# A change to a kernel

A Trainium2 kernel in raw Bass. Each change is traced through the code before it is run; then its result is given, and at the end why.

## The inputs

From the reference program:

~~~python
D_MODEL = 1024
BATCH = 1
SEQ = 256
DEPTH = 4
DEC_BATCH = 8
DEC_SEQ = 1
PAST_LEN = 256
PAGE_SIZE = 128
N_MIXERS = 3
N_RET_LAYERS = (DEPTH + 2) // 3
N_POOL_LAYERS = (DEPTH + 1) // 3
N_ATT_LAYERS = DEPTH // 3
RET_HEADS = 4
RET_DK = D_MODEL // RET_HEADS
RET_DV = 2 * D_MODEL // RET_HEADS
RET_CHUNK = 128
RET_IN = 2 * RET_HEADS * RET_DK + 2 * RET_HEADS * RET_DV
POOL_WINDOWS = (2, 4, 8, 16)
POOL_GROUPS = len(POOL_WINDOWS)
POOL_GW = D_MODEL // POOL_GROUPS
POOL_PREV = max(POOL_WINDOWS) - 1
ATT_GROUPS = ((128, 1), (512, 4), (2048, 16))
ATT_HEADS = 16
ATT_DH = D_MODEL // ATT_HEADS
ATT_IN = len(ATT_GROUPS) * 3 * ATT_HEADS * ATT_DH
FFN_HIDDEN = ((8 * D_MODEL + 3 * 256 - 1) // (3 * 256)) * 256
NORM_EPS = 1e-6
GN_EPS = 1e-5
NEG_INF = -1e30
kernel_name = 'hybrid_retention_pool_dilated_decoder_step'
_drawn_inputs = setup_inputs
def setup_inputs(seed: int = 0) -> dict:
    key = jax.random.key(seed)
    ks = jax.random.split(key, 16)
    d = D_MODEL
    def nrm(k, shape, scale=1.0):
        return jax.random.normal(k, shape, jnp.float32) * scale
    wb = [min(w, PAST_LEN) for (w, _) in ATT_GROUPS]
    return {
        'x_prompt': nrm(ks[0], (BATCH, SEQ, d)),
        'x_sample': nrm(ks[1], (DEC_BATCH, DEC_SEQ, d)),
        'state_ret': nrm(ks[2], (N_RET_LAYERS, DEC_BATCH, RET_HEADS, RET_DK, RET_DV)),
        'state_pool': nrm(ks[3], (N_POOL_LAYERS, DEC_BATCH, POOL_PREV, d)),
        'cache_kv_g0': nrm(ks[4], (N_ATT_LAYERS, DEC_BATCH, wb[0], 2, ATT_HEADS, ATT_DH)),
        'cache_kv_g1': nrm(ks[5], (N_ATT_LAYERS, DEC_BATCH, wb[1], 2, ATT_HEADS, ATT_DH)),
        'cache_kv_g2': nrm(ks[6], (N_ATT_LAYERS, DEC_BATCH, wb[2], 2, ATT_HEADS, ATT_DH)),
        'norm_gains': 1.0 + nrm(ks[7], (DEPTH, 4, d), 0.05),
        'w_in_ret': nrm(ks[8], (N_RET_LAYERS, d, RET_IN), d ** -0.5),
        'w_out_ret': nrm(ks[9], (N_RET_LAYERS, RET_HEADS * RET_DV, d), (RET_HEADS * RET_DV) ** -0.5),
        'w_grp_pool': nrm(ks[10], (N_POOL_LAYERS, POOL_GROUPS, POOL_GW, POOL_GW), POOL_GW ** -0.5),
        'scale_pool': 1.0 + nrm(ks[11], (N_POOL_LAYERS, d), 0.1),
        'w_in_attn': nrm(ks[12], (N_ATT_LAYERS, d, ATT_IN), d ** -0.5),
        'w_out_attn': nrm(ks[13], (N_ATT_LAYERS, d, d), d ** -0.5),
        'w_ffn_in': nrm(ks[14], (DEPTH, d, 2 * FFN_HIDDEN), d ** -0.5),
        'w_ffn_out': nrm(ks[15], (DEPTH, FFN_HIDDEN, d), FFN_HIDDEN ** -0.5),
    }
def setup_inputs(seed=0):
    import zlib
    import numpy as np
    out = dict(_drawn_inputs(seed))
    spreads = {}
    factors = {}
    for name, (base, spread) in spreads.items():
        noise = np.random.default_rng([zlib.crc32(name.encode()), seed]).standard_normal(out[name].shape)
        drawn = base * np.exp(spread * noise) if base else spread * noise
        out[name] = __import__('jax').numpy.asarray(drawn.astype(out[name].dtype))
    for name, factor in factors.items():
        out[name] = (out[name] * factor).astype(out[name].dtype)
    return out
~~~

## The kernel

This version passes the check below. Parts that the changes do not touch are left out, as marked.

~~~python
from contextlib import ExitStack
import numpy as np
import concourse.bass as bass
from concourse import mybir
F32 = mybir.dt.float32
F32R = mybir.dt.float32r
ALU = mybir.AluOpType
ACT = mybir.ActivationFunctionType
AX = mybir.AxisListType
P = 128
D = 1024
SEQ = 256
DECB = 8
T = SEQ + DECB
KD = D // P
DEPTH = 4
FFN = 2816
KF = FFN // P
# ... lines 19 to 21 left out
WINDOWS = (2, 4, 8, 16)
PREV = 15
EPS_RMS, EPS_GN = 1e-6, 1e-5
GAMMA = [1.0 - 2.0 ** (-5 - h) for h in range(RH)]
UC = 256
UMAX = 8 * UC
RAW = 3
SPL = 3
ST = 5
FO_K = ((0, 6), (6, 11), (11, 17), (17, 22))
N_SUB = 2 * DEPTH
# ... lines 33 to 35 left out
def shape_tables():
# ... lines 37 to 41 left out
    lg = np.log1p(-np.exp2(-5.0 - np.arange(RH)))
    n = np.arange(P)
    ret = np.zeros((P, RET_TAB), np.float32)
    for h in range(RH):
        d = n[None, :] - n[:, None]
        ret[:, h * P:(h + 1) * P] = np.where(d >= 0, np.exp(np.maximum(d, 0) * lg[h]), 0.0) / 16.0
        ret[:, (RH + h) * P:(RH + h + 1) * P] = (np.exp((n + 1.0) * lg[h]) / 16.0)[None, :]
# ... lines 49 to 59 stand in the diff
    for c in range(2):
        for g, (w, dil) in enumerate(GROUPS):
            q = (c * P + n)[:, None]
            j = np.arange((c + 1) * P)[None, :]
# ... lines 64 to 83 left out
def trunk(nc, io):
    (x_prompt, x_sample, state_ret, state_pool, cache0, cache1, cache2, gains_d, w_in_ret, w_out_ret,
     w_grp, scale_pool, w_in_attn, w_out_attn, w_ffn_in, w_ffn_out, t_base, t_ret, t_pool, t_att,
     y_prompt, y_sample, ret_p, ret_s, pool_p, pool_s, kv0_p, kv0_s, kv1_p, kv1_s, kv2_p, kv2_s) = io
# ... lines 88 to 91 left out
    where = {}
    for sub in range(N_SUB):
        lay = sub // 2
# ... lines 95 to 128 left out
    size = [int(np.prod(u.shape[1:])) for u in units]
    on_pool = []
    for sub in range(N_SUB):
# ... lines 132 to 138 stand in the diff
    npair = 0
    for sub in range(N_SUB):
        pair_at[sub, "in"] = npair
        if sub % 2:
            npair += KF
# ... lines 144 to 150 left out
    POOL_SUB, ATT_SUB = 2, 4
    def out_end(sub):
        return where[sub + 1, "in"] if sub + 1 < N_SUB else NU
    def x_at(sub, k):
        return 5 * sub + (1, 2, 3, 3, 4, 4, 5, 5)[k]
    def gn_cols(h, late=False):
        if h < RH - 1:
# ... lines 158 to 164 stand in the diff
            return stack.enter_context(nc.sbuf_tensor(name, shape, dt))
        def sem(name):
            return ctx.enter_context(nc.semaphore(name))
        acc = ctx.enter_context(nc.psum_tensor("acc", [P, 4, 512], F32))
        mix = ctx.enter_context(nc.psum_tensor("mix", [P, 4, 512], F32))
        raw = sb("raw", [P, RAW, UMAX])
        w_hi = sb("w_hi", [P, SPL, UMAX], F32R)
        w_lo = sb("w_lo", [P, SPL, UMAX], F32R)
# ... lines 173 to 182 stand in the diff
        warm = sb("warm", [P, 1])
        ident, ones = tbase[:, 0:P], tbase[:, P:2 * P]
        eps_rms, eps_gn = tbase[:, 2 * P:2 * P + 1], tbase[:, 2 * P + 1:2 * P + 2]
        with ExitStack() as s:
            h_hi = sb("h_hi", [P, KF, T], F32R, s)
            h_lo = sb("h_lo", [P, KF, T], F32R, s)
# ... lines 189 to 192 left out
        with ExitStack() as s:
# ... lines 194 to 205 left out
            sel = sb("sel", [P, DECB], F32R, s)
            k_s = sb("k_s", [P, 2, 2, DECB], F32, s)
            tq = sb("tq", [P, RDV], F32, s)
            gsq = sb("gsq", [P, 4, T], F32, s)
# ... lines 210 to 223 stand in the diff
            ak = sb("ak", [P, 2, 3, 2, T], F32, s)
            avrow = sb("avrow", [P, 2, 3, 2, UC], F32, s)
            srow = sb("srow", [DECB, 3, 2, UC], F32, s)
# ... lines 227 to 246 left out
        dP, dst = sq[0:32, 6, 0:UC], sq[0:32, 7, 2 * P:2 * P + 4]
# ... lines 248 to 262 left out
        hi_split, lo_by_dve, lo_by_pool = sem("hi_split"), sem("lo_by_dve"), sem("lo_by_pool")
        unit_done, half_done, acc_read = sem("unit_done"), sem("half_done"), sem("acc_read")
        init_turned, init_read = sem("init_turned"), sem("init_read")
        dve_step = sem("dve_step")
        y_squared, y_gained, post_summed = sem("y_squared"), sem("y_gained"), sem("post_summed")
        ao_hi_ready, ao_lo_ready = sem("ao_hi_ready"), sem("ao_lo_ready")
        stat, std_ready, rstd_ready = sem("stat"), sem("std_ready"), sem("rstd_ready")
        x_new, g_hi_ready, g_lo_ready = sem("x_new"), sem("g_hi_ready"), sem("g_lo_ready")
        x_squared, pre_summed = sem("x_squared"), sem("pre_summed")
# ... lines 272 to 284 left out
            sem("s1_ready"), sem("s1_stored"))
        g_silu = sem("g_silu")
        gn_sum, gn_mu, gn_cent, gn_sq, gn_var, gn_std, gn_out = (
# ... lines 288 to 299 stand in the diff
        row_stored = [sem(f"row_stored{i}") for i in range(2)]
        srow_stored = [sem(f"srow_stored{i}") for i in range(2)]
        sc_done, sc_biased, max_ready, p_exp, rl_ready, p_ready = (
# ... lines 303 to 314 left out
        def _(sp):
# ... lines 316 to 338 left out
            for half in range(2):
                cols = slice(512 * half, 512 * half + 512)
                sp.wait_ge(fin_by_act, 2 * half + 2)
                sp.dma_start(y_sample.rearrange("b s d -> (b s) d")[:, cols], srows_out[:, cols]).then_inc(stored, 16)
                sp.wait_ge(fin_by_dve, half + 1)
# ... lines 344 to 347 left out
        def _(act):
            A = nc.scalar.activation
            def hi(u):
                if u >= NU:
                    return
                act.wait_ge(raw_landed[u % RAW], 16 * (u // RAW + 1))
                if u >= SPL:
                    act.wait_ge(unit_done, u - SPL + 1)
                A(w_hi[:, u % SPL, 0:size[u]], raw[:, u % RAW, 0:size[u]], ACT.Copy).then_inc(hi_split, 1)
# ... lines 357 to 379 stand in the diff
                if p < 3:
                    act.wait_ge(acc_read, pair + 1)
                    A(sq[:, 2 * p:2 * p + 2, :], y[:, 2 * p:2 * p + 2, :], ACT.Square).then_inc(y_squared, 1)
                    act.wait_ge(y_squared, 5 * sub + p + 1)
                    post_gain(sub, p)
                else:
                    A(warm[:], eps_rms, ACT.Sqrt)
                    for t in range(2):
                        if t == 0:
# ... lines 389 to 396 stand in the diff
                act.wait_ge(acc_read, pair_at[sub, "out"] + 4)
                post_gain(sub, 3)
            act.dma_start(tbase[:], t_base).then_inc(in_tab, 16)
            act.dma_start(y[:, :, :].rearrange("p k t -> p (k t)")[:, 0:2 * D].rearrange("p (c d) -> p c d", c=2),
                          x_prompt[0].rearrange("(c p) d -> p c d", p=P)).then_inc(in_x, 16)
            sqf = sq[:, :, :].rearrange("p k t -> p (k t)")
            act.dma_start(sqf[0:DECB, 0:D], x_sample.rearrange("b s d -> (b s) d")).then_inc(in_x, 16)
            act.dma_start(sqf[0:16, D:2 * D], gains_d.rearrange("l g d -> (l g) d")).then_inc(in_x, 16)
            act.dma_start(sqf[16:17, D:2 * D], scale_pool).then_inc(in_x, 16)
            hi(0)
            hi(1)
            def ret_mixer(sub):
                r = ret_subs.index(sub)
                u0 = where[sub, "in"]
                if r:
                    act.wait_ge(unit_done, u0)
# ... lines 413 to 557 left out
            def ffn(sub):
                lay = sub // 2
                u0, uo = where[sub, "in"], where[sub, "out"]
# ... lines 561 to 566 stand in the diff
                    A(silu_gate[:, j % 2], gate[:, j % 2], ACT.Silu).then_inc(silu_done, 1)
                    hi(u0 + 2 * j + 3)
                    act.wait_ge(hid_ready, n + 1)
                    A(h_hi[:, 2 * j:2 * j + 2, :], hid[:, j % 2], ACT.Copy).then_inc(h_hi_ready, 1)
                for p in range(4):
# ... lines 572 to 599 stand in the diff
                act.wait_ge(cache_zeroed, 2)
                act.dma_start(tatt[:], t_att).then_inc(tab_att, 16)
# ... lines 602 to 613 left out
                def row_out(n):
# ... lines 615 to 617 left out
                    dst = avrow[:, par, g] if kv else akrow
# ... lines 619 to 631 left out
                    if g == 0:
                        src = dst[:, 1, :]
                    else:
                        out, src = out.rearrange("(c p) n -> p c n", p=P), dst
# ... lines 636 to 739 left out
            for half in range(2):
                cols = slice(512 * half, 512 * half + 512)
                act.wait_ge(fin_turned, 3 * half + 1)
                A(rows_out[:, 0, cols], mix[:, half, :], ACT.Copy).then_inc(fin_by_act, 1)
                act.wait_ge(fin_turned, 3 * half + 3)
                A(srows_out[:, cols], acc[0:DECB, half, :], ACT.Copy).then_inc(fin_by_act, 1)
        @block.vector
        def _(dve):
            TT, TS, STT = nc.vector.tensor_tensor, nc.vector.tensor_scalar, nc.vector.scalar_tensor_tensor
# ... lines 749 to 753 left out
            def link(ins):
                dve.wait_ge(dve_step, mark(ins))
            def wide(ap, n):
                return ap.unsqueeze(1).broadcast_to([ap.shape[0], n, ap.shape[-1]])
            def lo(u):
                if u >= NU or on_pool[u]:
                    return
                dve.wait_ge(hi_split, u + 1)
                TT(w_lo[:, u % SPL, 0:size[u]], raw[:, u % RAW, 0:size[u]],
                   w_hi[:, u % SPL, 0:size[u]].bitcast(F32), ALU.subtract).then_inc(lo_by_dve, 1)
# ... lines 764 to 770 stand in the diff
                STT(g_lo[:, k, :], xT[:, k, :],
# ... lines 772 to 784 stand in the diff
                if p == 3:
                    dve.wait_ge(y_squared, 5 * sub + 3)
                    TT(sq[:, 0:2, :], sq[:, 0:2, :], sq[:, 4:6, :], ALU.add).then_inc(post_summed, 1)
# ... lines 788 to 802 stand in the diff
                if p == 2:
                    dve.wait_ge(y_squared, 5 * sub + 2)
                    link(TT(sq[:, 0:2, :], sq[:, 0:2, :], sq[:, 2:4, :], ALU.add))
            def post_update(sub):
                dve.wait_ge(std_ready, 2 * sub + 2)
                link(nc.vector.reciprocal(rstd_post[:], std[:]))
# ... lines 809 to 813 left out
                def added(a, b):
                    dve.wait_ge(dve_step, done[a])
                    TT(xT[:, a:b, :], xT[:, a:b, :], y[:, a:b, :], ALU.add).then_inc(x_new, 1)
# ... lines 817 to 832 left out
                if nxt < N_SUB:
                    pre_sum(nxt)
                    g_rest(nxt, 6)
                    g_rest(nxt, 7)
# ... lines 837 to 843 stand in the diff
            lo(0)
            for k in range(KD):
# ... lines 846 to 848 left out
            def ret_mixer(sub):
                r = ret_subs.index(sub)
                u0 = where[sub, "in"]
# ... lines 852 to 890 left out
                    def evac(s):
                        dst = (rq[:, par], rk[:], rv[:, 0], rv[:, 1], gT[:, par, 0:2, :], gT[:, par, 2:4, :])[s]
                        dve.wait_ge(unit_done, ub + s + 1)
                        TT(dst, pair_bank(pb + s), wide(rstd_pre[:], 2), ALU.mult).then_inc(acc_read, 1)
# ... lines 895 to 952 left out
                dve.wait_ge(ro_hi_ready, 5 * r + 5)
                TT(ro_lo[:, 12:16, SEQ:T], oT[:, 1, :, SEQ:T], ro_hi[:, 12:16, SEQ:T].bitcast(F32), ALU.subtract)\
# ... lines 955 to 965 stand in the diff
                    TT(gate[:, j % 2], pair_bank(p0 + 2 * j), wide(rstd_pre[:], 2), ALU.mult).then_inc(acc_read, 1)
                    lo(u0 + 2 * j + 3)
                    dve.wait_ge(unit_done, u0 + 2 * j + 2)
                    if n:
                        dve.wait_ge(hid_ready, n)
                    TT(up[:], pair_bank(p0 + 2 * j + 1), wide(rstd_pre[:], 2), ALU.mult).then_inc(acc_read, 1)
                    dve.wait_ge(acc_read, p0 + 2 * j + 2)
# ... lines 973 to 975 left out
                    TT(hid[:, j % 2], up[:], silu_gate[:, j % 2], ALU.mult).then_inc(hid_ready, 1)
                for p in range(4):
                    for j in range(4):
# ... lines 979 to 1014 stand in the diff
                def pv_evac(i):
                    quad, hh, c = i // 8, i % 8 // 2, i % 2
# ... lines 1017 to 1020 left out
                def biased(i):
# ... lines 1022 to 1026 left out
                    STT(sc[i % 2][:, 0:n], TB[c], -float(s_first[4 * quad + hh]), scores_in(i)[:, 0:n],
                        ALU.mult, ALU.add).then_inc(sc_biased, 1)
# ... lines 1029 to 1142 left out
        def _(pool):
            TT = nc.gpsimd.tensor_tensor
            def lo(u):
                if u >= NU or not on_pool[u]:
                    return
                pool.wait_ge(hi_split, u + 1)
                TT(w_lo[:, u % SPL, 0:size[u]], raw[:, u % RAW, 0:size[u]],
                   w_hi[:, u % SPL, 0:size[u]].bitcast(F32), ALU.subtract).then_inc(lo_by_pool, 1)
            def ret_mixer(sub):
                r = ret_subs.index(sub)
                u0 = where[sub, "in"]
# ... lines 1154 to 1156 left out
                def ro_lo_part(h):
                    cols = gn_cols(h)
                    pool.wait_ge(ro_hi_ready, 5 * r + h + 1)
                    TT(ro_lo[:, 4 * h:4 * h + 4, cols], oT[:, h % 2, :, cols],
                       ro_hi[:, 4 * h:4 * h + 4, cols].bitcast(F32), ALU.subtract).then_inc(ro_lo_ready, 1)
# ... lines 1162 to 1170 left out
            def ffn(sub):
                lay = sub // 2
                u0 = where[sub, "in"]
                for j in range(KF // 2):
                    lo(u0 + 2 * j + 2)
                    pool.wait_ge(h_hi_ready, (KF // 2) * lay + j + 1)
# ... lines 1177 to 1182 stand in the diff
            for sub in range(N_SUB):
# ... lines 1184 to 1195 stand in the diff
                    pool.wait_ge(lo_by_pool, lo_count[where[sub, "in"] + 1])
                    pool.wait_ge(unit_done, where[sub, "in"])
# ... lines 1198 to 1209 left out
        def _(pe):
            MM, TR = nc.tensor.matmul, nc.tensor.transpose
            def proj(u, pair, x_hi, x_lo, ks, first=True, last=True, ready=None, at=0,
                     done=True, between=()):
                between = dict(enumerate(between))
                def part_over(j, k):
                    if k == len(ks) - 1 and ready is None and between.get(j):
                        between[j]()
                pe.wait_ge(hi_split, u + 1)
                if first and pair >= 2:
                    pe.wait_ge(acc_read, pair - 1)
                order = [(t, k) for t in range(2) for k in range(len(ks))]
                if ready is not None:
                    order = [(t, k) for k in range(len(ks)) for t in range(2)]
                for t, k in order:
                    if ready is not None and t == 0:
                        ready(ks[k])
                    o = (at + k) * UC + t * P
                    out, wh = acc[:, 2 * (pair % 2) + t, 0:T], w_hi[:, u % SPL, o:o + P]
                    MM(out, wh, x_hi[:, ks[k], :], start=first and k == 0, stop=False)
                    MM(out, wh, x_lo[:, ks[k], :], start=False, stop=False)
                    part_over(t, k)
                pe.wait_ge(lo_by_pool if on_pool[u] else lo_by_dve, lo_count[u])
                for t, k in order:
                    o = (at + k) * UC + t * P
                    ins = MM(acc[:, 2 * (pair % 2) + t, 0:T], w_lo[:, u % SPL, o:o + P], x_hi[:, ks[k], :],
                             start=False, stop=last and k == len(ks) - 1)
                    if t == 0:
                        part_over(2, k)
                if done:
                    ins.then_inc(unit_done, 1)
            def proj_two(sub):
# ... lines 1242 to 1245 left out
                for k in range(KD):
# ... lines 1247 to 1249 left out
                    for i in range(2):
                        for t in range(2):
                            out, wh = acc[:, 2 * ((pair + i) % 2) + t, 0:T], w_hi[:, (u + i) % SPL, k * UC + t * P:
# ... lines 1253 to 1255 left out
                    for i in range(2):
# ... lines 1257 to 1262 left out
                        if k == KD - 1:
                            ins.then_inc(unit_done, 1)
            def proj_last(u, pair, x_hi, x_lo, ks, first):
                pe.wait_ge(hi_split, u + 1)
                pe.wait_ge(lo_by_pool if on_pool[u] else lo_by_dve, lo_count[u])
                if first:
                    pe.wait_ge(acc_read, pair - 1)
                for t in range(2):
                    out = acc[:, 2 * (pair % 2) + t, 0:T]
                    for k in range(len(ks)):
                        wh = w_hi[:, u % SPL, k * UC + t * P:k * UC + t * P + P]
                        MM(out, wh, x_hi[:, ks[k], :], start=first and k == 0, stop=False)
                        MM(out, wh, x_lo[:, ks[k], :], start=False, stop=False)
                    for k in range(len(ks)):
                        ins = MM(out, w_lo[:, u % SPL, k * UC + t * P:k * UC + t * P + P], x_hi[:, ks[k], :],
                                 start=False, stop=(k == len(ks) - 1))
                    ins.then_inc(unit_done if t else half_done, 1)
            def column_sums(parts, signal):
                for j, (src, wait) in enumerate(parts):
                    if wait:
                        pe.wait_ge(*wait)
# ... lines 1284 to 1293 stand in the diff
            sqf = sq[:, :, :].rearrange("p k t -> p (k t)")
            pe.wait_ge(in_tab, 16)
            pe.wait_ge(in_x, 64)
            for k in range(KD):
# ... lines 1298 to 1304 left out
            def ret_mixer(sub):
                r = ret_subs.index(sub)
                u0 = where[sub, "in"]
# ... lines 1308 to 1438 left out
                for p in (2, 3):
                    for j in range(2):
                        if (p, j) == (3, 1):
                            proj_last(uo + 7, po + 3, ro_hi, ro_lo, list(range(8, 16)), first=False)
                        else:
                            proj(uo + 2 * p + j, po + p, ro_hi, ro_lo, list(range(8 * j, 8 * j + 8)),
                                 first=(j == 0), last=(j == 1))
            def ffn(sub):
                lay = sub // 2
                u0, uo = where[sub, "in"], where[sub, "out"]
# ... lines 1449 to 1454 stand in the diff
                        pe.wait_ge(h_lo_ready, (KF // 2) * lay + (b + 1) // 2)
                        if (p, j) == (3, 3):
                            proj_last(uo + 15, po + 3, h_hi, h_lo, list(range(a, b)), first=False)
# ... lines 1458 to 1483 stand in the diff
                turned, scored = [0], [0]
                def banks_free():
# ... lines 1486 to 1500 left out
                def turn_rows(m):
                    quad, g, kind = m // 9, m % 9 // 3, m % 3
                    src = ak[:, quad % 2, g] if kind == 1 else av
# ... lines 1504 to 1617 left out
                proj(uo, po, g_hi, g_lo, [0, 1, 2, 3], last=False, ready=ao_wait, done=False)
                values(31)
                proj(uo, po, g_hi, g_lo, [4, 5], first=False, last=False, ready=ao_wait, at=4, done=False)
                proj(uo, po, g_hi, g_lo, [6, 7], first=False, ready=ao_wait, at=6)
# ... lines 1622 to 1624 left out
            for sub in range(N_SUB):
                if sub % 2:
                    ffn(sub)
                elif sub == POOL_SUB:
                    pool_mixer(sub)
                elif sub == ATT_SUB:
                    att_mixer(sub)
# ... lines 1632 to 1638 stand in the diff
                pe.wait_ge(x_new, x_at(N_SUB, 4 * half + 3))
                for c in range(3):
                    for k in range(4):
                        kk = 4 * half + k
                        if c < 2:
                            ins = TR(mix[:, 2 * c + half, k * P:(k + 1) * P], xT[:, kk, c * P:(c + 1) * P], ident)
# ... lines 1645 to 1668 left out
~~~

## The check

Each version is built for the chip and then run in the instruction-level simulator with its race detector on. The run must end, and the outputs must be finite and agree with the reference within bounds. A version can fail by a data race, a semaphore race, a deadlock, NaN or inf, wrong values, a read of memory that it has not written, or a refusal by the build. The simulator fills memory that was never written with NaN and refuses most reads of bytes that still belong to an earlier tile. The race detector takes semaphore waits and drains, with what follows from them, as order. Queue order serves between TensorE's matmuls and transposes, except in the row-tile case below; on another engine it does not order a compute instruction's write after an earlier compute instruction's read, whatever the distance. It also counts as data races, when nothing orders them, two engines on one PSUM bank and 32-partition quadrant, reads included; two matmuls from different row tiles of one tiling mode into one bank and quadrant; and two Pool instructions in which different Q7 cores both read or both write the same 16 partitions, the cores being counted from each operand's start partition. A wait on an engine's compute instruction covers its earlier compute instructions. Most reads of SBUF or PSUM bytes last written under another tensor's name are refused, padding included.

## Change 1, to the kernel above

~~~diff
--- before.py
+++ after.py
@@ -49,11 +49,9 @@
         ret[:, 2 * RH * P + h] = np.exp((P - 1.0 - n) * lg[h])
     for b in range(DECB):
         ret[:, 2 * RH * P + RH + b] = (n % 32 == b)
-    pool = np.zeros((P, 4 * T), np.float32)
+    pool = np.zeros((P, 4 * 16), np.float32)
     for g, w in enumerate(WINDOWS):
-        cnt = np.full(T, float(w))
-        cnt[0:SEQ] = np.minimum(np.arange(SEQ) + 1, w)
-        pool[:, g * T:(g + 1) * T] = 1.0 / cnt
+        pool[:, 16 * g:16 * g + 16] = w / np.minimum(np.arange(16) + 1.0, w)
     s = slopes()
     att = np.zeros((P, ATT_TAB), np.float32)
     at = 0
@@ -132,7 +130,9 @@
         end = where[sub + 1, "in"] if sub + 1 < N_SUB else NU
         whole = sub % 2 == 0 and sub // 2 % 3 == 0
         after = sub % 2 == 1 and sub // 2 % 3 == 0
-        on_pool += [u % 2 == 1 or (whole and n >= 2) or (after and n < 2)
+        pooled, next_pooled = sub == 2, sub == 3
+        on_pool += [n == 0 if next_pooled and n < 2 else
+                    u % 2 == 1 or ((whole or pooled) and n >= 2) or (after and n < 2)
                     for n, u in enumerate(range(where[sub, "in"], end))]
     lo_count = [sum(on_pool[v] == on_pool[u] for v in range(u + 1)) for u in range(NU)]
     pair_at = {}
@@ -158,7 +158,9 @@
             return slice(0, T)
         return slice(SEQ, T) if late else slice(0, SEQ)
     def gbase(sub):
-        return KD * (sub - (1 if sub > POOL_SUB else 0))
+        return KD * sub
+    def sums_at(sub):
+        return sub + 1 - (1 if sub > POOL_SUB else 0)
     ctx = ExitStack()
     with ctx:
         def sb(name, shape, dt=F32, stack=ctx):
@@ -173,10 +175,12 @@
         xT = sb("xT", [P, KD, T])
         y = sb("y", [P, KD, T])
         sq = sb("sq", [P, KD, T])
-        g_hi = sb("g_hi", [P, KD, T], F32R)
-        g_lo = sb("g_lo", [P, KD, T], F32R)
+        g_hi_all = sb("g_hi", [P, KD, T + DECB], F32R)
+        g_lo_all = sb("g_lo", [P, KD, T + DECB], F32R)
+        g_hi, g_lo = g_hi_all[:, :, 0:T], g_lo_all[:, :, 0:T]
+        prev_hi, prev_lo = g_hi_all[:, :, T:T + DECB], g_lo_all[:, :, T:T + DECB]
         tbase = sb("tbase", [P, 2 * P + 2])
-        gains = sb("gains", [P, KD, 17])
+        gains = sb("gains", [P, KD, 18])
         std = sb("std", [P, T])
         rstd_post = sb("rstd_post", [P, T])
         rstd_pre = sb("rstd_pre", [P, T])
@@ -210,14 +214,14 @@
             grstd = sb("grstd", [P, T], F32, s)
             st = sb("st", [P, ST, 2, RDV], F32, s)
         with ExitStack() as s:
-            tpool = sb("tpool", [P, 4, T], F32, s)
-            xn = sb("xn", [P, KD, T], F32, s)
-            pad = sb("pad", [P, 2, 2, 16 + SEQ], F32, s)
-            wsum = sb("wsum", [P, 2, T], F32, s)
-            zf = sb("zf", [P, 2, 2, T], F32, s)
+            sb("ffn_span", [P, 2 * KF * T + 14 * T], F32, s)
+            tpool = sb("tpool", [P, 4, 16], F32, s)
+            pad = sb("pad", [P, 2, 2, 16 + T], F32, s)
+            lev = sb("lev", [P, 2, 2, 16 + SEQ], F32, s)
             prev = sb("prev", [DECB * PREV, D], F32, s)
-            prevT = sb("prevT", [P, KD, DECB * PREV], F32, s)
-            pout = sb("pout", [16, 2, D], F32, s)
+            prev_sum = sb("prev_sum", [P, KD, DECB], F32, s)
+            tail = sb("tail", [P, KD, PREV + DECB], F32, s)
+            pout = sb("pout", [PREV + DECB, D], F32, s)
         with ExitStack() as s:
             tatt = sb("tatt", [P, ATT_TAB], F32, s)
             aq = sb("aq", [P, 2, 3, 2, T], F32, s)
@@ -288,12 +292,11 @@
             sem("gn_sum"), sem("gn_mu"), sem("gn_cent"), sem("gn_sq"), sem("gn_var"),
             sem("gn_std"), sem("gn_out"))
         ro_hi_ready, ro_lo_ready = sem("ro_hi_ready"), sem("ro_lo_ready")
-        tab_pool, prev_in, pool_copied = sem("tab_pool"), sem("prev_in"), sem("pool_copied")
-        prev_turned, prevT_ready, xn_ready, xn_turned, pout_ready, pool_stored = (
-            sem("prev_turned"), sem("prevT_ready"), sem("xn_ready"), sem("xn_turned"), sem("pout_ready"),
-            sem("pool_stored"))
-        z_ready, z_hi_ready, z_lo_ready, pad_zeroed = (
-            sem("z_ready"), sem("z_hi_ready"), sem("z_lo_ready"), sem("pad_zeroed"))
+        tab_pool, prev_in, pool_stored = sem("tab_pool"), sem("prev_in"), sem("pool_stored")
+        prev_turned, prev_summed, prev_hi_ready, prev_lo_ready, pad_zeroed = (
+            sem("prev_turned"), sem("prev_summed"), sem("prev_hi_ready"), sem("prev_lo_ready"), sem("pad_zeroed"))
+        pooled, tail_ready, tail_turned, pout_ready = (
+            sem("pooled"), sem("tail_ready"), sem("tail_turned"), sem("pout_ready"))
         tab_att, cache_zeroed, kc_in, vc_in = sem("tab_att"), sem("cache_zeroed"), sem("kc_in"), sem("vc_in")
         row_turned, row_evac, kv_stored = sem("row_turned"), sem("row_evac"), sem("kv_stored")
         new_k_in, new_v_in = sem("new_k_in"), sem("new_v_in")
@@ -357,23 +360,24 @@
             def pre_norm(sub):
                 kind = 0 if sub % 2 == 0 else 2
                 for j in range(4):
-                    if sub != POOL_SUB:
-                        for k in (2 * j, 2 * j + 1):
-                            act.wait_ge(x_new, x_at(sub, k))
-                            A(g_hi[:, k, :], xT[:, k, :], ACT.Copy,
-                              scale=gains[:, k, 4 * (sub // 2) + kind:4 * (sub // 2) + kind + 1])\
-                                .then_inc(g_hi_ready, 1)
+                    for k in (2 * j, 2 * j + 1):
+                        act.wait_ge(x_new, x_at(sub, k))
+                        A(g_hi[:, k, :], xT[:, k, :], ACT.Copy,
+                          scale=gains[:, k, 4 * (sub // 2) + kind:4 * (sub // 2) + kind + 1])\
+                            .then_inc(g_hi_ready, 1)
                     act.wait_ge(x_new, x_at(sub, 2 * j + 1))
                     A(sq[:, 2 * j:2 * j + 2, :], xT[:, 2 * j:2 * j + 2, :], ACT.Square).then_inc(x_squared, 1)
-                if sub != POOL_SUB:
-                    hi(where[sub, "in"] + 2)
+                hi(where[sub, "in"] + 2)
+                if sub == POOL_SUB:
+                    hi(where[sub, "in"] + 3)
+                    hi(where[sub, "in"] + 4)
                 act.wait_ge(stat, 2 * sub + 1)
                 A(std[:], mix[:, 0, 0:T], ACT.Sqrt, bias=eps_rms, scale=1.0 / D).then_inc(std_ready, 1)
             def post_gain(sub, p):
                 kind = 1 if sub % 2 == 0 else 3
                 for k in (2 * p, 2 * p + 1):
-                    ins = A(y[:, k, :], y[:, k, :], ACT.Copy,
-                            scale=gains[:, k, 4 * (sub // 2) + kind:4 * (sub // 2) + kind + 1])
+                    column = 17 if sub == POOL_SUB else 4 * (sub // 2) + kind
+                    ins = A(y[:, k, :], y[:, k, :], ACT.Copy, scale=gains[:, k, column:column + 1])
                 ins.then_inc(y_gained, 1)
             def post_square(sub, p):
                 pair = pair_at[sub, "out"] + p
@@ -389,8 +393,7 @@
                             act.wait_ge(half_done, sub + 1)
                         else:
                             act.wait_ge(unit_done, out_end(sub))
-                        A(sq[:, 6 + t, :], acc[:, 2 * (pair % 2) + t, 0:T], ACT.Square,
-                          scale=gains[:, 6 + t, 16:17] if sub == POOL_SUB else 1.0).then_inc(y_squared, 1)
+                        A(sq[:, 6 + t, :], acc[:, 2 * (pair % 2) + t, 0:T], ACT.Square).then_inc(y_squared, 1)
             def post_std(sub):
                 act.wait_ge(stat, 2 * sub + 2)
                 A(std[:], mix[:, 0, 0:T], ACT.Sqrt, bias=eps_rms, scale=1.0 / D).then_inc(std_ready, 1)
@@ -561,6 +564,26 @@
                 p0 = pair_at[sub, "in"]
                 for j in range(KF // 2):
                     n = (KF // 2) * lay + j
+                    if sub == POOL_SUB - 1 and j == 1:
+                        act.dma_start(prev[:], state_pool[0].rearrange("b s d -> (b s) d")).then_inc(prev_in, 16)
+                        act.dma_start(tpool[:], t_pool.rearrange("p (g t) -> p g t", g=4)).then_inc(tab_pool, 16)
+                        act.dma_start(pool_s[0, :, 0:PREV - 1, :], state_pool[0, :, 1:PREV, :])\
+                            .then_inc(pool_stored, 16)
+                    if sub == POOL_SUB - 1 and j == 7:
+                        act.wait_ge(prev_summed, 1)
+                        for g, w in enumerate(WINDOWS):
+                            ins = A(prev_hi[:, 2 * g:2 * g + 2, :], prev_sum[:, 2 * g:2 * g + 2, :], ACT.Copy,
+                                    scale=1.0 / w)
+                        ins.then_inc(prev_hi_ready, 1)
+                    if sub == POOL_SUB + 1 and j == 1:
+                        act.wait_ge(tail_turned, 1)
+                        for half in range(2):
+                            A(pout[:, 512 * half:512 * half + 512], mix[0:PREV + DECB, 2 + half, :], ACT.Copy)\
+                                .then_inc(pout_ready, 1)
+                    if sub == POOL_SUB + 1 and j == 2:
+                        act.wait_ge(pout_ready, 2)
+                        act.dma_start(pool_p[0, 0], pout[0:PREV, :]).then_inc(pool_stored, 16)
+                        act.dma_start(pool_s[0, :, PREV - 1, :], pout[PREV:PREV + DECB, :]).then_inc(pool_stored, 16)
                     if j:
                         hi(u0 + 2 * j + 2)
                     act.wait_ge(acc_read, p0 + 2 * j + 1)
@@ -572,28 +595,21 @@
                     for j in range(4):
                         hi(uo + 4 * p + j + 2)
                     post_square(sub, p)
+                if sub == POOL_SUB + 1:
+                    act.wait_ge(pool_stored, 48)
                 post_std(sub)
             def pool_mixer(sub):
-                u0 = where[sub, "out"]
-                act.wait_ge(pad_zeroed, 1)
-                act.dma_start(tpool[:], t_pool.rearrange("p (g t) -> p g t", g=4)).then_inc(tab_pool, 16)
-                act.dma_start(prev[:], state_pool[0].rearrange("b s d -> (b s) d")).then_inc(prev_in, 16)
-                act.dma_start(pool_s[0, :, 0:PREV - 1, :], state_pool[0, :, 1:PREV, :]).then_inc(pool_stored, 16)
-                for k in range(4):
-                    act.wait_ge(xn_turned, k + 1)
-                    n = (PREV, PREV, DECB, DECB)[k]
-                    A(pout[0:n, k // 2, (k % 2) * 512:(k % 2) * 512 + 512], mix[0:n, k, :], ACT.Copy)\
-                        .then_inc(pout_ready, 1)
-                act.wait_ge(pout_ready, 4)
-                act.dma_start(pool_p[0, 0], pout[0:PREV, 0, :]).then_inc(pool_stored, 16)
-                act.dma_start(pool_s[0, :, PREV - 1, :], pout[0:DECB, 1, :]).then_inc(pool_stored, 16)
                 for g in range(4):
-                    act.wait_ge(z_ready, g + 1)
-                    A(g_hi[:, 2 * g:2 * g + 2, :], zf[:, g % 2], ACT.Copy).then_inc(z_hi_ready, 1)
-                for p in range(4):
-                    hi(u0 + p + 2)
-                    post_square(sub, p)
-                act.wait_ge(pool_stored, 48)
+                    act.wait_ge(pooled, g + 1)
+                    for k in (2 * g, 2 * g + 1):
+                        ins = A(sq[:, k, :], y[:, k, :], ACT.Square, scale=gains[:, k, 16:17])
+                        if k % 2 or g == 3:
+                            ins.then_inc(y_squared, 1)
+                    if g < 3:
+                        act.wait_ge(y_squared, 5 * sub + g + 1)
+                        post_gain(sub, g)
+                    if g == 2:
+                        hi(where[sub, "in"] + 5)
                 post_std(sub)
             def att_mixer(sub):
                 u0, p0, uo = where[sub, "in"], pair_at[sub, "in"], where[sub, "out"]
@@ -764,7 +780,7 @@
             def pair_bank(pair):
                 return acc[:, 2 * (pair % 2):2 * (pair % 2) + 2, 0:T]
             def g_rest(sub, k):
-                if sub == N_SUB or sub == POOL_SUB:
+                if sub == N_SUB:
                     return
                 kind = 0 if sub % 2 == 0 else 2
                 dve.wait_ge(g_hi_ready, gbase(sub) + k + 1)
@@ -772,13 +788,15 @@
                     gains[:, k, 4 * (sub // 2) + kind:4 * (sub // 2) + kind + 1],
                     g_hi[:, k, :].bitcast(F32), ALU.mult, ALU.subtract).then_inc(g_lo_ready, 1)
             def pre_sum(sub):
+                if sub == POOL_SUB:
+                    return
                 dve.wait_ge(x_squared, 4 * sub + 2)
                 link(TT(sq[:, 0:2, :], sq[:, 0:2, :], sq[:, 2:4, :], ALU.add))
             def pre_rest(sub):
-                dve.wait_ge(x_squared, 4 * sub + 3)
-                TT(sq[:, 0:2, :], sq[:, 0:2, :], sq[:, 4:6, :], ALU.add).then_inc(pre_summed, 1)
                 if sub != POOL_SUB:
-                    lo(where[sub, "in"] + 2)
+                    dve.wait_ge(x_squared, 4 * sub + 3)
+                    TT(sq[:, 0:2, :], sq[:, 0:2, :], sq[:, 4:6, :], ALU.add).then_inc(pre_summed, 1)
+                lo(where[sub, "in"] + 2)
                 dve.wait_ge(std_ready, 2 * sub + 1)
                 link(nc.vector.reciprocal(rstd_pre[:], std[:]))
             def post_evac(sub, p, u):
@@ -788,15 +806,10 @@
                 pair = pair_at[sub, "out"] + p
                 if p < 3:
                     dve.wait_ge(unit_done, u + 1)
-                if p == 3 or sub == POOL_SUB:
+                if p == 3:
                     for t in range(2):
-                        if p == 3:
-                            dve.wait_ge(y_squared, 5 * sub + 4 + t)
-                        dst, src = y[:, 2 * p + t, :], acc[:, 2 * (pair % 2) + t, 0:T]
-                        if sub == POOL_SUB:
-                            ins = TS(dst, src, gains[:, 2 * p + t, 16:17], None, ALU.mult)
-                        else:
-                            ins = nc.vector.tensor_copy(dst, src)
+                        dve.wait_ge(y_squared, 5 * sub + 4 + t)
+                        ins = nc.vector.tensor_copy(y[:, 6 + t, :], acc[:, 2 * (pair % 2) + t, 0:T])
                     ins.then_inc(acc_read, 1)
                 else:
                     nc.vector.tensor_copy(y[:, 2 * p:2 * p + 2, :], pair_bank(pair)).then_inc(acc_read, 1)
@@ -837,7 +850,7 @@
                     pre_rest(nxt)
             for k in range(KD):
                 dve.wait_ge(init_turned, k + 1)
-                nc.vector.tensor_copy(gains[:, k, :], mix[:, k % 4, T:T + 17])
+                nc.vector.tensor_copy(gains[:, k, 0:17], mix[:, k % 4, T:T + 17])
                 nc.vector.tensor_copy(xT[:, k, :], mix[:, k % 4, 0:T]).then_inc(init_read, 1)
             dve.wait_ge(init_read, KD)
             dve.sem_inc(x_new, 5)
@@ -955,11 +968,31 @@
                     .then_inc(ro_lo_ready, 1)
                 for p in range(4):
                     post_evac(sub, p, where[sub, "out"] + (2, 3, 5, 7)[p])
+            def prev_part(sub):
+                lay = (sub + 1) // 2
+                TT(gains[:, :, 17], gains[:, :, 16], gains[:, :, 4 * lay + 1], ALU.mult)
+                dve.wait_ge(prev_turned, 1)
+                for g, w in enumerate(WINDOWS):
+                    back = mix[:, 1 + g // 2, (g % 2) * 240:(g % 2) * 240 + 240]\
+                        .rearrange("p (k b s) -> p k b s", k=2, b=DECB)
+                    ins = nc.vector.tensor_reduce(prev_sum[:, 2 * g:2 * g + 2, :], back[:, :, :, PREV + 1 - w:PREV],
+                                                  AX.X, ALU.add)
+                ins.then_inc(prev_summed, 1)
+            def prev_rest():
+                dve.wait_ge(prev_hi_ready, 1)
+                for g, w in enumerate(WINDOWS):
+                    ins = STT(prev_lo[:, 2 * g:2 * g + 2, :], prev_sum[:, 2 * g:2 * g + 2, :], 1.0 / w,
+                              prev_hi[:, 2 * g:2 * g + 2, :].bitcast(F32), ALU.mult, ALU.subtract)
+                ins.then_inc(prev_lo_ready, 1)
             def ffn(sub):
                 lay = sub // 2
                 u0, uo, p0 = where[sub, "in"], where[sub, "out"], pair_at[sub, "in"]
                 for j in range(KF // 2):
                     n = (KF // 2) * lay + j
+                    if sub == POOL_SUB - 1 and j == 6:
+                        prev_part(sub)
+                    if sub == POOL_SUB - 1 and j == 8:
+                        prev_rest()
                     if j:
                         lo(u0 + 2 * j + 2)
                     dve.wait_ge(unit_done, u0 + 2 * j + 1)
@@ -979,36 +1012,44 @@
                         lo(uo + 4 * p + j + 2)
                     post_evac(sub, p, uo + 4 * p + 3)
             def pool_mixer(sub):
-                u0 = where[sub, "out"]
-                for k in range(KD):
-                    ins = STT(xn[:, k, :], xT[:, k, :], gains[:, k, 4 * (sub // 2):4 * (sub // 2) + 1],
-                              rstd_pre[:], ALU.mult, ALU.mult)
-                ins.then_inc(xn_ready, 1)
-                dve.wait_ge(prev_turned, 1)
-                n = DECB * PREV
-                link(nc.vector.tensor_copy(prevT[:].rearrange("p (b k) n -> p b (k n)", b=2), mix[:, 1:3, 0:4 * n]))
-                dve.sem_inc(prevT_ready, 1)
-                dve.wait_ge(xn_ready, 1)
+                u0, p0 = where[sub, "in"], pair_at[sub, "out"]
+                def evac(g):
+                    w = WINDOWS[g]
+                    banks = acc[:, 2 * ((p0 + g) % 2):2 * ((p0 + g) % 2) + 2, :]
+                    dve.wait_ge(unit_done, u0 + g + 1)
+                    if g >= 2:
+                        dve.wait_ge(pooled, g - 1)
+                        dve.wait_ge(acc_read, p0 + g - 1)
+                    link(TT(pad[:, g % 2, :, 16:], banks[:, :, 0:T], wide(rstd_pre[:], 2), ALU.mult))
+                    STT(y[:, 2 * g:2 * g + 2, SEQ:T], pad[:, g % 2, :, 16 + SEQ:], 1.0 / w - 1.0,
+                        banks[:, :, T:T + DECB], ALU.mult, ALU.add).then_inc(acc_read, 1)
+                def window(g):
+                    w = WINDOWS[g]
+                    src = pad[:, g % 2]
+                    if g:
+                        dve.wait_ge(pooled, g)
+                    for level in range(g + 1):
+                        sh, dst = 2 ** level, lev[:, level % 2]
+                        link(TT(dst[:, :, 16:], src[:, :, 16:16 + SEQ], src[:, :, 16 - sh:16 + SEQ - sh], ALU.add))
+                        src = dst
+                    link(TT(src[:, :, 16:32], src[:, :, 16:32], wide(tpool[:, g, :], 2), ALU.mult))
+                    STT(y[:, 2 * g:2 * g + 2, 0:SEQ], src[:, :, 16:], 1.0 / w, pad[:, g % 2, :, 16:16 + SEQ],
+                        ALU.mult, ALU.subtract).then_inc(pooled, 1)
                 dve.wait_ge(pad_zeroed, 1)
                 dve.wait_ge(tab_pool, 16)
-                for g, w in enumerate(WINDOWS):
-                    pair = xn[:, 2 * g:2 * g + 2, :]
-                    link(nc.vector.tensor_copy(pad[:, 0, :, 16:], pair[:, :, 0:SEQ]))
-                    for lev in range(g + 1):
-                        sh, src, dst = 2 ** lev, pad[:, lev % 2], pad[:, 1 - lev % 2, :, 16:]
-                        if lev == g:
-                            dst = wsum[:, :, 0:SEQ]
-                        link(TT(dst, src[:, :, 16:], src[:, :, 16 - sh:16 + SEQ - sh], ALU.add))
-                    back = prevT[:, 2 * g:2 * g + 2, :].rearrange("p k (b s) -> p k b s", b=DECB)
-                    link(nc.vector.tensor_reduce(wsum[:, :, SEQ:T], back[:, :, :, PREV + 1 - w:PREV], AX.X, ALU.add))
-                    link(TT(wsum[:, :, SEQ:T], wsum[:, :, SEQ:T], pair[:, :, SEQ:T], ALU.add))
-                    link(TT(wsum[:], wsum[:], wide(tpool[:, g, :], 2), ALU.mult))
-                    if g >= 2:
-                        dve.wait_ge(z_lo_ready, g - 1)
-                    TT(zf[:, g % 2], wsum[:], pair, ALU.subtract).then_inc(z_ready, 1)
-                for p in range(4):
-                    lo(u0 + p + 2)
-                    post_evac(sub, p, u0 + p)
+                evac(0)
+                evac(1)
+                window(0)
+                evac(2)
+                window(1)
+                evac(3)
+                window(2)
+                window(3)
+                link(TT(tail[:], xT[:, :, SEQ - PREV:T], wide(rstd_pre[:, SEQ - PREV:T], KD), ALU.mult))
+                TT(tail[:], tail[:], gains[:, :, 4 * (sub // 2):4 * (sub // 2) + 1]
+                   .broadcast_to([P, KD, PREV + DECB]), ALU.mult).then_inc(tail_ready, 1)
+                for j in (3, 4, 5):
+                    lo(u0 + j)
             def att_mixer(sub):
                 u0, p0, uo = where[sub, "in"], pair_at[sub, "in"], where[sub, "out"]
                 s_first = slopes()[0]
@@ -1177,6 +1218,9 @@
                     TT(h_lo[:, 2 * j:2 * j + 2, :], hid[:, j % 2], h_hi[:, 2 * j:2 * j + 2, :].bitcast(F32),
                        ALU.subtract).then_inc(h_lo_ready, 1)
                     lo(u0 + 2 * j + 3)
+                    if sub == POOL_SUB - 1 and j == 2:
+                        nc.gpsimd.memset(pad[:], 0.0)
+                        nc.gpsimd.memset(lev[:], 0.0).then_inc(pad_zeroed, 1)
                 for j in range(16):
                     lo(where[sub, "out"] + j + 2)
             lo(1)
@@ -1184,12 +1228,6 @@
                 if sub % 2:
                     ffn(sub)
                 elif sub == POOL_SUB:
-                    pool.wait_ge(unit_done, where[sub, "in"])
-                    nc.gpsimd.memset(pad[:], 0.0).then_inc(pad_zeroed, 1)
-                    for g in range(4):
-                        pool.wait_ge(z_hi_ready, g + 1)
-                        TT(g_lo[:, 2 * g:2 * g + 2, :], zf[:, g % 2], g_hi[:, 2 * g:2 * g + 2, :].bitcast(F32),
-                           ALU.subtract).then_inc(z_lo_ready, 1)
                     for p in range(4):
                         lo(where[sub, "out"] + p + 2)
                 elif sub == ATT_SUB:
@@ -1284,10 +1322,18 @@
                     ins = MM(mix[:, 0, 0:T], ones, src, start=(j == 0), stop=(j == len(parts) - 1))
                 ins.then_inc(signal, 1)
             def pre_stat(sub):
-                column_sums([(sq[:, 0, :], (pre_summed, sub + 1)), (sq[:, 1, :], None),
+                column_sums([(sq[:, 0, :], (pre_summed, sums_at(sub))), (sq[:, 1, :], None),
                              (sq[:, 6, :], (x_squared, 4 * sub + 4)), (sq[:, 7, :], None)], stat)
             def post_stat(sub):
-                column_sums([(sq[:, 0, :], (post_summed, sub + 1)), (sq[:, 1, :], None),
+                if sub == POOL_SUB:
+                    column_sums([(sq[:, k, :], (y_squared, 5 * sub + (1, 1, 2, 2, 3, 3, 4, 5)[k])) for k in range(KD)],
+                                stat)
+                    pe.wait_ge(tail_ready, 1)
+                    for k in range(KD):
+                        ins = TR(mix[0:PREV + DECB, 2 + k // 4, (k % 4) * P:(k % 4 + 1) * P], tail[:, k, :], ident)
+                    ins.then_inc(tail_turned, 1)
+                    return
+                column_sums([(sq[:, 0, :], (post_summed, sums_at(sub))), (sq[:, 1, :], None),
                              (sq[:, 6, :], (y_squared, 5 * sub + 4)), (sq[:, 7, :], (y_squared, 5 * sub + 5))], stat)
             KK = list(range(KD))
             yf = y[:, :, :].rearrange("p k t -> p (k t)")
@@ -1449,6 +1495,13 @@
                 p0, po = pair_at[sub, "in"], pair_at[sub, "out"]
                 proj_two(sub)
                 for j in range(2, KF):
+                    if sub == POOL_SUB - 1 and j == 9:
+                        pe.wait_ge(prev_in, 16)
+                        n = DECB * PREV
+                        for k in range(KD):
+                            ins = TR(mix[:, 1 + k // 4, (k % 4) * n:(k % 4 + 1) * n], prev[:, k * P:(k + 1) * P],
+                                     ident[0:n, 0:n])
+                        ins.then_inc(prev_turned, 1)
                     proj(u0 + j, p0 + j, g_hi, g_lo, KK)
                 for p in range(4):
                     for j, (a, b) in enumerate(FO_K):
@@ -1458,26 +1511,31 @@
                         else:
                             proj(uo + 4 * p + j, po + p, h_hi, h_lo, list(range(a, b)), first=(j == 0), last=(j == 3))
             def pool_mixer(sub):
-                pre_stat(sub)
-                pe.wait_ge(prev_in, 16)
-                n = DECB * PREV
-                for k in range(KD):
-                    ins = TR(mix[:, 1 + k // 4, (k % 4) * n:(k % 4 + 1) * n], prev[:, k * P:(k + 1) * P],
-                             ident[0:n, 0:n])
-                ins.then_inc(prev_turned, 1)
-                pe.wait_ge(xn_ready, 1)
-                pe.wait_ge(prevT_ready, 1)
-                for bank in range(4):
-                    for k in range(4):
-                        a, b = (SEQ - PREV, SEQ) if bank < 2 else (SEQ, T)
-                        ins = TR(mix[0:b - a, bank, k * P:(k + 1) * P], xn[:, 4 * (bank % 2) + k, a:b], ident)
-                    ins.then_inc(xn_turned, 1)
-                for g in range(4):
-                    pe.wait_ge(z_lo_ready, g + 1)
-                    if g < 3:
-                        proj(where[sub, "out"] + g, pair_at[sub, "out"] + g, g_hi, g_lo, [2 * g, 2 * g + 1])
-                    else:
-                        proj_last(where[sub, "out"] + g, pair_at[sub, "out"] + g, g_hi, g_lo, [6, 7], first=True)
+                u0, p0 = where[sub, "in"], pair_at[sub, "out"]
+                def group(g):
+                    u, pair, width = u0 + g, p0 + g, T + DECB
+                    pe.wait_ge(hi_split, u + 1)
+                    pe.wait_ge(acc_read, pair - 1)
+                    for k in range(2):
+                        pe.wait_ge(g_lo_ready, gbase(sub) + 2 * g + k + 1)
+                        for t in range(2):
+                            out = acc[:, 2 * (pair % 2) + t, 0:width]
+                            wh = w_hi[:, u % SPL, k * UC + t * P:k * UC + t * P + P]
+                            MM(out, wh, g_hi_all[:, 2 * g + k, :], start=(k == 0), stop=False)
+                            MM(out, wh, g_lo_all[:, 2 * g + k, :], start=False, stop=False)
+                    pe.wait_ge(lo_by_pool if on_pool[u] else lo_by_dve, lo_count[u])
+                    for k in range(2):
+                        for t in range(2):
+                            ins = MM(acc[:, 2 * (pair % 2) + t, 0:width],
+                                     w_lo[:, u % SPL, k * UC + t * P:k * UC + t * P + P], g_hi_all[:, 2 * g + k, :],
+                                     start=False, stop=(k == 1))
+                    ins.then_inc(unit_done, 1)
+                pe.wait_ge(prev_lo_ready, 1)
+                group(0)
+                group(1)
+                column_sums([(sq[:, k, :], (x_squared, 4 * sub + k // 2 + 1)) for k in range(KD)], stat)
+                group(2)
+                group(3)
             def att_mixer(sub):
                 u0, p0 = where[sub, "in"], pair_at[sub, "in"]
                 uo, po = where[sub, "out"], pair_at[sub, "out"]
@@ -1632,7 +1690,7 @@
                 else:
                     ret_mixer(sub)
                 post_stat(sub)
-                if sub + 1 < N_SUB and sub + 1 != POOL_SUB:
+                if sub + 1 < N_SUB:
                     for j in range(14):
                         MM(mix[:, 1, 0:P], ident, ones, start=True, stop=True)
             for half in range(2):
~~~

### Trace

1. The hunks in order:
   - The pool table shrinks to 4×16 correction factors.
   - `on_pool` changes for subs 2 and 3.
   - `gbase` becomes `KD * sub`, and `sums_at` is new.
   - `g_hi`/`g_lo` widen to T+8 columns, and `gains` gets column 17.
   - The pool stack becomes `ffn_span`, `tpool`, `pad`, `lev`, `prev`, `prev_sum`, `tail`, `pout`. The pool semaphores are renamed.
   - ACT `pre_norm`, `post_gain` and `post_square` change. ACT `ffn` takes the `prev`, `tpool` and `pout` work, and ACT `pool_mixer` is rewritten.
   - DVE `g_rest`, `pre_sum`, `pre_rest` and `post_evac` change. `prev_part` and `prev_rest` are new, and `pool_mixer` is rewritten.
   - Pool zeroes `pad` and `lev` during sub 1.
   - PE `pre_stat`/`post_stat`, the sub 1 transposes, `pool_mixer` and the warm-up matmuls change.

2. Unit numbers. Ret has 24+8 units, ffn 22+16, pool 4. So sub 2 starts at 70, sub 3 at 74 and sub 4 at 112. In sub 2, unit 70 is on DVE and 71, 72, 73 on Pool. In sub 3, 74 is on Pool and 75 on DVE, then odd units on Pool. Pool issues lo 72, 73, 74 from `where[sub, "out"] + p + 2`, and DVE issues 75 from `u0 + j`. Both lists ascend, so `lo_count` matches.

3. Does ACT block in `pre_norm(2)`? It issues hi 72, 73, 74. Unit 73 waits for `unit_done` 71 and unit 74 for 72, so units 70 and 71 must finish. `group(0)` and `group(1)` run before the stat and need only sub 1's `acc_read`, `g_lo_ready`, `prev_lo_ready` and splits already under way. The last is `hi(75)` at g == 2, waiting for `unit_done` 73. `group(2)` needs `evac(0)`, which needs `std_ready`. No cycle.

4. Do the sub 1 insertions deadlock? ACT loads `prev` at j=1, PE transposes at unit 9, DVE sums at j=6 (units 12, 13), ACT copies at j=7, and DVE finishes at j=8. PE unit 9 depends on evacuations of pairs before it, not on DVE j=6. Each edge goes forward.

5. Counts. In sub 2, `y_squared` rises 1, 1, 1, then 2 for g=3, making 5. The stat waits 11, 11, 12, 12, 13, 13, 14, 15 match. `y_gained` gets three in the mixer and one in `post_std`. `acc_read` gets four from `evac`. `pre_summed` and `post_summed` get none in sub 2, and `sums_at(3)` is 3. `pool_stored` gets 3×16 = 48. All agree.

6. Values. `prev_sum` holds the last w−1 rows and `prev_hi`+`prev_lo` hold that sum over w, unscaled by rstd. The evacuation gives (1/w−1)·proj plus the previous projection, which is the pooled token minus itself. In the prompt path w=2 takes shift 1 and w=16 takes shifts 1, 2, 4, 8, all with zero left margins of 16. The first 16 columns get w/min(n+1,w), then 1/w. Column 17 is the pool scale times gain 5, and the squares carry the scale. The arithmetic holds.

7. Legality and PSUM. Matmul width 272 fits a 512-column bank. Each STT has at most one PSUM input. The Trainium skill's PSUM page requires engines to be kept apart by bank and quadrant. `mix` banks 1 and 2 are written at unit 9 and read after `prev_turned`. The next writes to them follow DVE evacuations that come later than the reduce. Banks 2 and 3 are read by ACT after `tail_turned`, and later hi splits cover that read.

8. Hazards inside DVE. `pad[:, g % 2]` is rewritten at g=2 after `pooled` 1 and `acc_read` p0+1, and at g=3 after `pooled` 2 and `acc_read` p0+2. The `lev` levels are linked, and `window(g)` waits for `pooled` g. These close.

9. Layout. `ffn_span` is 58·264·4 = 61248 bytes. Then `tpool` ends at 61504, `pad` at 65984, `lev` at 70336, `prev` at 74432, `prev_sum` at 74688, `tail` at 75424 and `pout` at 79520. The old pool stack summed to 39488 bytes, so it never reached this zone. The common buffers take about 121260 bytes, leaving about 91700 under the 208 KiB that the skill's SBUF page gives as usable. The pool stack fits.

10. Who else owns 61–79 KB? The ret stack ends with `st`, 5·2·512·4 = 20480 bytes. With the whole ret stack under 91.7 KB, `st` starts at or before about 71.2 KB and so reaches into the `pad`–`pout` zone unless it ended below 61 KB. Now `prev` is filled by `act.dma_start(prev[:], ...)` at sub 1, j=1, and Pool runs `memset(pad[:])` and `memset(lev[:])` at j=2 after `h_hi_ready`. Does anything shown order these after the last DMA stores out of `st`? `h_hi_ready`, `acc_read` and `unit_done` come from compute, not from a store's completion. The store waits are in left-out ret lines, so this stays open.

11. The far end. `pout` is read by two DMAs issued in `ffn(3)` at j=2. Their completion is waited for only by `act.wait_ge(pool_stored, 48)`, after `post_square(sub, 3)`. Pool enters sub 4 on `lo_by_pool` for unit 113 and `unit_done` 112. ACT's hi(113) is issued before its wait, and PE finishes unit 111 without it. So neither wait carries the stores' completion to Pool. Its next lines produce `cache_zeroed`, which ACT awaits before `tatt`.

12. Overlap at that end. The shown attention buffers after `tatt` (`aq`, `ak`, `avrow`, `srow`) take 12672+12672+12288+6144 = 43776 bytes. With a table of at least 4.6 KB, the unseen ones start near 48 KB or later. Cache buffers lying over 75424–79520 are plausible; those lines are left out. In the old code ACT awaited 48 inside sub 2, long before, and that earlier order is gone.

13. Weighing. Counts, deadlock, values and banks close. The riskiest accesses are writes to the zone above 61 KB unordered with DMA reads: Pool's cache zeroing against `pout`, and the early `prev`/`pad` writes against stores from `st`. The shown waits close neither, though unseen placement and left-out store waits decide. The forecast leans to a data race, with a pass the main alternative.

Verdict before the run: it fails with a data race (chance of passing: 46 in 100).

### Result

The version deadlocked.

~~~text
DeadlockException: Deadlock detected!
simulate(): machine quiescent with 57 timeline(s) still parked — deadlock:
  core 0 I-12101: parked on SemWait { wait: SyncWait { sync_type: semaphore, id: 114, ant_name: Some("y_squared"), wait_mode: sem_ge_imm, wait_value: Some(19), wait_reg: None }, receive_overhead_ns: 29 }
  core 0 I-1685: parked on SemWait { wait: SyncWait { sync_type: semaphore, id: 109, ant_name: Some("half_done"), wait_mode: sem_ge_imm, wait_value: Some(4), wait_reg: None }, receive_overhead_ns: 8 }
[cut]
~~~

## Trying a fix

The message has two printed waits. `y_squared` for 19 is DVE's `5 * sub + 4` in `post_evac` at sub 3. `half_done` for 4 is ACT's `sub + 1` in `post_square(3, 3)`; ACT raises `y_squared` to 19 only behind it. Only `proj_last` raises `half_done`, once per sub before the change. The new `pool_mixer` runs all four units through `group`, which raises only `unit_done`, so sub 2 adds nothing. Subs 0, 1 and 3 bring the count to 3, and every later wait is one too high as well. Step 5 recounts the other counters but not this one. The repair can expect one increment fewer after sub 2, which `sums_at(sub)` already gives for the two sum counters. An added increment in `group` would signal something that nobody awaits in sub 2.

~~~diff
--- before.py
+++ after.py
@@ -391,5 +391,5 @@
                     for t in range(2):
                         if t == 0:
-                            act.wait_ge(half_done, sub + 1)
+                            act.wait_ge(half_done, sums_at(sub))
                         else:
                             act.wait_ge(unit_done, out_end(sub))
~~~

The waits become 1 and 2 for subs 0 and 1, then 3 to 7 for subs 3 to 7, matching one `proj_last` per sub other than 2. Each still covers its own sub's first half bank. No space or new semaphore is added. What remains is a fault that the deadlock may have hidden: Pool's cache zeroing at sub 4 is not visibly ordered after the DMA reads of `pout`. Left-out placement decides that, so a pass is likelier but not sure. Chance of passing: 68 in 100.

The patched version passed the check.

The run confirms that the corrected wait ends the deadlock, in the simulator, not on a chip. It is a cure and gives up nothing: each wait names its own sub's increment. Raising `half_done` once at the end of `group(3)` would serve too. "DVE's `5 * sub + 4`" is not proven: PE's `post_stat` waits for `y_squared` 19 as well. That later subs each signal once rested partly on left-out attention lines.

## Why change 1 failed

A wait for at least a count must name a value that the increments before it reach, and a count of `sub + 1` assumes one increment in every sub. The rule comes from the code. Before the change the pool mixer ended in `proj_last(..., first=True)`, which kept that assumption true.

A chip would be harmed too: the Trainium skill's page "Debugging Trainium Hangs" names an unsatisfiable semaphore wait as a cause of hangs. Not run on a chip.

The trace in hindsight. Step 5 went wrong. It recounted `y_squared`, `y_gained`, `acc_read`, `pre_summed`, `post_summed` and `pool_stored`, wrote "All agree", and left out `half_done`. Step 13 then declared deadlock closed. No step listed what the removed call of `proj_last` signalled.

The wait `act.wait_ge(half_done, sub + 1)` is printed just above the altered `y_squared` line. The new helper `sums_at` was a clue, since it corrects the same skip for two other semaphores.

Steps 10 to 12 suspected races between stores and later writes in the upper SBUF zone, on guessed placement. The patched version leaves all those accesses unchanged, and the race detector let them through. That does not support the forecast, though it settles nothing about the chip.

To carry over. When a sub stops calling a helper that increments semaphores, list every semaphore the helper signalled and recount each wait that counted on those increments, here the waits in later subs whose value is computed from the sub number.
